# A change to a kernel

A Trainium2 kernel in raw Bass. Each change is traced through the code before it is run; then its result is given, and at the end why.

## The inputs

From the reference program:

~~~python
D_MODEL = 1024
BATCH = 1
SEQ = 256
DEPTH = 2
EPS = 1e-6
M_HEADS = 4
M_DH = D_MODEL // 8
M_W = M_HEADS * M_DH
M_CHUNK = 128
CONV_K = 4
B_HEADS = 8
B_DH = D_MODEL // 16
B_W = B_HEADS * B_DH
MOBA_BLOCK = 256
MOBA_TOPK = 3
MOBA_QCHUNK = 64
C_HEADS = 8
C_DH = D_MODEL // 16
C_VDH = 2 * C_DH
C_W = C_HEADS * C_VDH
C_QBLOCK = 128
PEER_HEADS = 8
PEER_NKEYS = 128
PEER_N = PEER_NKEYS * PEER_NKEYS
PEER_DK = 256
PEER_TOPK = 16
PEER_TOK_CHUNK = 128
IN_EVEN = 4 * M_W + 2 * M_HEADS + 3 * B_W
MIX_EVEN = M_W + B_W
IN_ODD = 4 * C_HEADS * C_DH + C_HEADS * C_VDH
N_EVEN = (DEPTH + 1) // 2
N_ODD = DEPTH // 2
DEPTH_2 = 1
HEAD_DIM = 64
MEM_LEN = 256
GRID_W = 64
NA_HEADS = D_MODEL // (2 * HEAD_DIM)
NA_WIN_ROWS = 8
NA_WIN_COLS = 16
DIL_PAIRS = ((128, 1), (512, 4), (2048, 16))
DIL_GROUPS = len(DIL_PAIRS)
DIL_HEADS_PER_GROUP = D_MODEL // (4 * HEAD_DIM)
DIL_HEADS = DIL_GROUPS * DIL_HEADS_PER_GROUP
DIL_BLOCK = 128
MEM_HEADS = 4
T5_BUCKETS = 32
T5_MAX_DIST = 1024
def setup_inputs(seed=0):
    out = dict(first_inputs(seed))
    for name, value in second_inputs(seed + 1).items():
        if name != "x":
            out[name + "_2"] = value
    return out
def setup_inputs(seed=0):
    import zlib
    import numpy as np
    out = dict(_drawn_inputs(seed))
    spreads = {}
    factors = {'norm_mix_g': 2.987,
     'ev_igate_b': 8.0,
     'ev_mnorm_g': 2.896,
     'ev_qn_g': 3.937,
     'ev_kn_g': 5.23,
     'od_qn_g': 4.071,
     'od_kn_g': 3.066,
     'g_mix_2': 2.908,
     'qk_gain_2': 3.791,
     't5_table_2': 3.173,
     'g_mem_2': 8.0,
     'b_r1_2': 50.44,
     'b_r2_2': 27.112,
     'od_onorm_g': 3.363,
     'na_rpb_2': 5.596,
     'g_ffn_2': 8.0}
    for name, (base, spread) in spreads.items():
        noise = np.random.default_rng([zlib.crc32(name.encode()), seed]).standard_normal(out[name].shape)
        drawn = base * np.exp(spread * noise) if base else spread * noise
        out[name] = jnp.asarray(drawn.astype(out[name].dtype))
    for name, factor in factors.items():
        out[name] = (out[name] * factor).astype(out[name].dtype)
    return out
~~~

## The kernel

This version passes the check below. Parts that the changes do not touch are left out, as marked.

~~~python
import math
from contextlib import ExitStack
import numpy as np
import concourse.bass as bass
from concourse import mybir
F32 = mybir.dt.float32
U32 = mybir.dt.uint32
ALU = mybir.AluOpType
ACT = mybir.ActivationFunctionType
AX = mybir.AxisListType
P = 128
D = 1024
S = 256
T = S // P
KT = D // P
EPS = 1e-6
NEG = -1e30
RING = 4
CH = 512
# ... lines 20 to 35 left out
N_EXP, N_GRP, PER_GRP = 32, 4, 8
ROW_HOMES = (4, 5, 6, 7, 2, 3, 0, 1)
MOE_RING = 6
AHEAD = 8
QUAD = 4
QUADS = N_EXP // QUAD
CAP = P // QUAD
FULL = CAP
PIECES = 12
# ... lines 45 to 84 left out
def weight_stream():
# ... lines 86 to 88 left out
    for n in (2, 3, 0, 1):
        slots.append(("ada", view("ada_w", 0, n * CH), [("part", n), ("quarters", n)]))
    vecs = [("vec", view("ada_w", l, n * CH), [("sum" if l == 0 or n >= 10 else "row", l, n)])
# ... lines 92 to 116 left out
    rows("out0", ("ev_w_out", 0), CH, ("y", CH))
    vec(4)
    for n in range(4):
        slots.append(("wq0", view("peer_wq", 0, n * CH), [("tile0", 0, 4 * n)]))
# ... lines 121 to 131 left out
    for n in range(2):
        rows("out2", ("w_out_2", 0), n * CH, ("y", n * CH))
# ... lines 134 to 137 left out
def attention_segments(stage, v):
# ... lines 139 to 142 left out
    def unit(chunk, base, parts):
        u = len(units)
        units.append(dict(chunk=chunk, base=base, n=len(parts), first=len(segs)))
        for i, (qt, kt, b, bias, val) in enumerate(parts):
            segs.append(dict(u=u, i=i, q=qt[b:b + 64, :], k=kt[b:b + 64, :], bias=bias, v=val, first=i == 0,
                             last=i == len(parts) - 1, keys=(P, S) if bias[0] == "alibi" else (S, S)))
# ... lines 149 to 173 left out
def program(nc, a, out):
    ctx = ExitStack()
    with ctx:
        ctx.enter_context(nc.allow_non_contiguous_dma(reason="small parameter columns"))
        def sb(name, shape, dt=F32):
            return ctx.enter_context(nc.sbuf_tensor(name, shape, dt))
        def sem(name):
            return ctx.enter_context(nc.semaphore(name))
        x = sb("x", [P, T, D])
        h = sb("h", [P, T, D])
        y_g2 = sb("y_g2", [P, 4 * D])
        y = y_g2[:, 0:T * D].rearrange("p (t n) -> p t n", t=T)
        g2 = y_g2[:, T * D:4 * D].rearrange("p (l n) -> p l n", l=2)
        hT = sb("hT", [P, KT, S])
        mod = sb("mod", [P, 5 * D])
        arena = sb("arena", [P, 32768])
        ring = arena[:, 0:RING * KT * CH].rearrange("p (r n) -> p r n", r=RING)
# ... lines 191 to 193 left out
        gvec = sb("gvec", [P, D])
        cst = sb("cst", [P, C_ALL])
        ada_b = sb("ada_b", [24, CH])
# ... lines 197 to 202 left out
        ada_rows = sb("ada_rows", [P, 3, CH])
# ... lines 204 to 215 left out
        ada_part = [work[:, 0:CH], work[:, CH:2 * CH]]
# ... lines 217 to 243 left out
        sp_ = ctx.enter_context(nc.psum_tensor("scores", [P, 2, 512], F32))
        tp = ctx.enter_context(nc.psum_tensor("turned", [P, 2, 512], F32))
# ... lines 246 to 361 left out
        p_in = [sem(f"p_in{i}") for i in range(AHEAD)]
        p_used = sem("p_used")
# ... lines 364 to 368 left out
        out_done = sem("out_done")
# ... lines 370 to 376 left out
        selt_moved = sem("selt_moved")
# ... lines 378 to 382 left out
        down_moved = sem("down_moved")
        scat_done = sem("scat_done")
        scat_read = sem("scat_read")
# ... lines 386 to 390 left out
        turns_of = dict(ada=(2, 0, 3, 1), vec=(2, 3), lead=(0, 1), last=(2, 3, 1, 0))
        place, before, use, taken, held = [], [], [], {}, [0] * RING
        for n, (name, _, _) in enumerate(slots):
            kind = name if name in ("ada", "vec") else "last" if name in ("in2", "out2") else "lead"
# ... lines 395 to 443 left out
        CONVS = 6
        flat_h = h[:, :, :].rearrange("p t n -> p (t n)")
        flat_y = y_g2[:, 0:T * D]
        weighed_w = [flat_y[:, CH * (i - 16):CH * (i - 15)] if i in (16, 17) else flat_h[:, CH * (i % 4):CH * (i % 4 + 1)] for i in range(VECS)]
        logits = {"moba": [work[:, CH * i:CH * (i + 1)] for i in range(4)],
                  "block2": [work[:, 0:3 * CH], flat_h[:, 0:3 * CH]]}
        turned_p = {"moba": [y[:, t, CH:2 * CH] for t in range(T)],
                    "block2": [work[:, 3 * CH:4 * CH], flat_h[:, 3 * CH:4 * CH]]}
        def logit(stage_name, sg, j, t):
# ... lines 453 to 455 left out
            c0 = CH * (j % 6 % 3)
            return slots_[j % 6 // 3][:, c0 + t * S:c0 + (t + 1) * S]
        def unit_logits(stage_name, u, t=None):
# ... lines 459 to 463 left out
            c0 = CH * (j % 6 % 3)
            both = buf[:, c0:c0 + un["n"] * CH].rearrange("p (g t n) -> p t g n", t=T, n=S)
            return both if t is None else both[:, t]
        def score_bank(j):
            return (sp_, gp)[j // 2 % 2][:, j % 2, :]
# ... lines 469 to 475 left out
        def norm_bank(stage_name, b):
            return op[:, 1, :] if stage_name == "moba" else (sp_[:, 0, :], sp_[:, 1, :], op[:, 0, :])[b]
# ... lines 478 to 518 left out
        t5_tab = flat_y[0:T5_BUCKETS, 3 * CH:3 * CH + 12]
        na_pad = tk[0:NA_HEADS * NDR, 5888:5888 + RW]
        moe_slot = [ring[:, place[len(slots) - RING + i], :] for i in range(RING)] + [zbuf[:, 0:4096], tk[:, 0:4096], arena[:, 28672:32768], y_g2[:, :]]
# ... lines 522 to 528 left out
        picked_in = zbuf[:, 6720:6784].rearrange("p (t n) -> p t n", t=T)
        w_in = zbuf[:, 7064:7128].rearrange("p (t n) -> p t n", t=T)
        picked = zbuf[:, 6800:6864].rearrange("p (t n) -> p t n", t=T)
        rank = zbuf[:, 6864:6928].rearrange("p (t n) -> p t n", t=T)
        w_over = zbuf[:, 6928:6992].rearrange("p (t n) -> p t n", t=T)
        below = zbuf[:, 6992:7056].rearrange("p (t n) -> p t n", t=T)
        over = zbuf[:, 7056:7058]
        flag = zbuf[:, 7058:7059].bitcast(U32)
        all_ones = gvec[:, 0:P]
        earlier = gvec[:, P:2 * P]
        xe = mod[:, 0:1024].rearrange("p (k n) -> p k n", k=KT)
        eout = mod[:, 1024:2048]
        selT = mod[:, 2048:2304].rearrange("p (t n) -> p t n", t=T)
        sel = mod[:, 2304:2560].rearrange("p (t n) -> p t n", t=T)
        selg = mod[:, 2560:2816].rearrange("p (t n) -> p t n", t=T)
# ... lines 544 to 549 stand in the diff
        def spill_src(j, e):
            v = w_e[j].rearrange("e (k p) n -> p e k n", p=P)
            if isinstance(e, int):
                return v[:, e, :, :]
            return v[:, bass.ds(e, 1), :, :].rearrange("p o k n -> p (o k) n")
        def piece_place(q, n):
            if isinstance(q, int) and q == 0 and n < AHEAD:
                return n
            return (n + PIECES - AHEAD) % MOE_RING
        def piece_landed(q, n):
            if isinstance(q, int) and q == 0 and n < AHEAD:
                return 16
            if piece_place(q, n) < 4:
                return q * 32 + (32 if n >= AHEAD else 16)
            return q * 32 + (16 if n >= MOE_RING else 0)
        def piece_src(q, n):
            if isinstance(q, int):
# ... lines 567 to 569 left out
        def _(sync):
# ... lines 571 to 597 left out
            def first_piece(n):
                sync.dma_start(moe_slot[n], piece_src(0, n)).then_inc(p_in[n], 16)
            def next_piece(q, n):
                r = piece_place(q, n)
                sync.dma_start(moe_slot[r], piece_src(q, n)).then_inc(p_in[r], 16)
# ... lines 603 to 606 left out
            sync.wait_ge(y_ready, 2)
            for n in range(RING, MOE_RING + 1):
                first_piece(n)
            sync.wait_ge(gemm_done, g_n)
            for n in range(2, RING):
                first_piece(n)
            sync.wait_ge(x_ready, 5 * T)
            first_piece(MOE_RING + 1)
            for n in range(AHEAD, PIECES):
                sync.wait_ge(p_used, n - AHEAD + 1)
                next_piece(0, n)
            for n in range(PIECES):
                sync.wait_ge(p_used, PIECES + n - (AHEAD if n < AHEAD - MOE_RING else MOE_RING) + 1)
                next_piece(1, n)
            with sync.Fori(2, QUADS) as q:
# ... lines 622 to 631 stand in the diff
                for s in range(MOE_RING):
                    e, j = divmod(s, 3)
                    sync.dma_start(spill_view(s, j), spill_src(j, e)).then_inc(p_in[s], 16)
                with sync.Fori(1, N_EXP // 2) as i:
                    for s in range(MOE_RING):
                        e, j = divmod(s, 3)
                        if j < 2:
                            sync.wait_ge(e_up, i * 8 + (4 * e + 2 * j + 2 - 8))
                        else:
                            sync.wait_ge(e_down, i * 8 + (4 * e + 4 - 8))
                        sync.dma_start(spill_view(s, j), spill_src(j, i * 2 + e)).then_inc(p_in[s], 16)
                sync.wait_ge(x_ready, 6 * T)
                sync.wait_ge(out_done, 16 * 2 * T)
                sync.dma_start(out[0].rearrange("(t p) n -> p t n", p=P), x[:]).then_inc(out_done, 16)
                sync.wait_ge(out_done, 16 * (2 * T + 1))
            sync.wait_ge(out_done, 16 * 2 * T)
        @block.gpsimd
        def _(pool):
# ... lines 650 to 654 left out
            def load_gain(n, src):
                if n >= 1:
                    pool.wait_ge(gvec_used, T * n)
                row = bass.AP(tensor=src.tensor, offset=src.offset, ap=[[0, P], [1, D]])
                pool.dma_start(gvec[:], row).then_inc(gvec_in, 16)
            def divide_rows(stage_name):
                units, segs = att[stage_name]
                u0 = unit_base[stage_name]
                for i, sg in enumerate(segs):
# ... lines 664 to 667 left out
                    if sg["keys"][0] == S:
                        c0 = CH * (i % 6 % 3)
                        rows = logits[stage_name][i % 6 // 3][:, c0:c0 + CH].rearrange("p (t n) -> p t n", t=T)
# ... lines 671 to 734 left out
        def _(pe):
            def project(name, part=slice(None), tile=None):
# ... lines 737 to 795 left out
            def turn_rows(rows, halves=2):
                for b in range(halves):
# ... lines 798 to 800 left out
                    for c in range(4):
                        k = 4 * b + c
                        mm = pe.transpose(tp[:, n % 2, c * P:(c + 1) * P], rows[:, k * P:(k + 1) * P], ident)
# ... lines 804 to 816 left out
            def head_spread(stage_name, i):
# ... lines 818 to 822 left out
                for half in range(2):
                    r = 32 * j + 16 * half
                    mm = pe.matmul(tp[64 * half:64 * (half + 1), i % 2, :], ident[:, r:r + 1].to_broadcast([P, 64]),
                                   norm_scale(b), start=True, stop=True)
                mm.then_inc(qk_spread, 1)
            def project_and_norm():
# ... lines 829 to 831 left out
                for m, tile, sums, spreads in steps:
                    project("in2", slice(m, m + 1), tile=tile)
# ... lines 834 to 837 left out
            def attention(stage_name):
# ... lines 839 to 850 left out
                def turn_weights(i):
# ... lines 852 to 855 left out
                    for c in range(T):
                        for t in range(T):
                            if c * P < sg["keys"][t]:
                                mm = pe.transpose(tp[:, i % 2, c * S + t * P:c * S + (t + 1) * P],
                                                  logit(stage_name, sg, i, t)[:, c * P:(c + 1) * P], ident)
                    mm.then_inc(t_done, 1)
                def sum_values(i):
# ... lines 863 to 867 left out
                    for c in range(T):
                        q0 = 0 if c * P < sg["keys"][0] else P
                        rows, c0 = sg["v"]
                        mm = pe.matmul(op[un["base"]:un["base"] + 64, sg["u"] // 2 % 2, q0:S], rows[:, c, c0:c0 + 64],
                                       turned_p[stage_name][i % 2][:, c * S + q0:(c + 1) * S],
                                       start=sg["first"] and c == 0, stop=sg["last"] and c == T - 1, skip_group_check=True)
# ... lines 874 to 883 left out
            def gates():
                for k in range(KT):
                    for part in range(2):
                        mm = pe.matmul(sp_[32 * part:32 * part + 4, part, 0:S], gate_w[:, k, 4 * part:4 * part + 4], hT[:, k, :],
                                       start=k == 0, stop=k == KT - 1)
                mm.then_inc(gates_mm, 1)
            def gate_columns():
# ... lines 891 to 893 left out
                for c, row in enumerate((G_, EM_)):
                    for t in range(T):
                        mm = pe.transpose(tp[:, 0, 4 * (2 * c + t):4 * (2 * c + t) + 4], row[:, t * P:(t + 1) * P], ident[0:4, 0:4])
                mm.then_inc(gates_t, 1)
            def mlstm():
                pe.wait_ge(silu_done, 8)
                pe.wait_ge(gates_c, 1)
                def scores(hh):
# ... lines 902 to 905 left out
                    pe.matmul(tp[:, hh % 2, 0:S], ident[0:4, hh:hh + 1].to_broadcast([4, P]), NM_,
                              start=True, stop=True).then_inc(mm_b, 1)
                    pe.matmul(sp_[:, hh % 2, 0:S], k[:, 0:P], q, start=True, stop=True)
                    pe.matmul(sp_[:, hh % 2, S:S + P], k[:, P:S], q[:, P:S], start=True, stop=True).then_inc(mm_s, 1)
# ... lines 910 to 927 left out
            def turn_keys(l):
# ... lines 929 to 932 left out
                for c in range(2):
                    mm = pe.transpose(sp_[:, 1, c * P:(c + 1) * P], keys[:, c, :], ident)
                mm.then_inc(keys_t, 1)
                pe.wait_ge(keys_m, l + 1)
            def score_first(m):
# ... lines 938 to 940 left out
                for c in range(4):
                    mm = pe.matmul(sp_[:, n % 2, c * P:(c + 1) * P], zt(4 * m + c)[:, 0:P], keysT[:, c % 2, :],
                                   start=True, stop=True)
                mm.then_inc(sub_done, 1)
            def score_part(l, t, head):
# ... lines 946 to 948 left out
                for c in range(2):
                    mm = pe.matmul(sp_[:, n % 2, c * P:(c + 1) * P], zt1[:, head % 2, c, :], keysT[:, c, :], start=True, stop=True)
                mm.then_inc(sub_done, 1)
            summed = [0]
            def sum_row(n):
# ... lines 954 to 956 left out
                for b in range(2):
                    mm = pe.matmul(op[:, b, :], diag[:, n % DIAGS, :], rowbuf[n % ROWS][:, D + b * 512:D + (b + 1) * 512],
# ... lines 959 to 971 left out
            def spread_columns():
                pe.wait_ge(ada_moved, 6)
                for m in range(4):
                    r = 32 * m
                    bank = (gp, tp)[m // 2][:, m % 2, :]
# ... lines 977 to 997 left out
            def turn_tile(src, t):
                for b in range(2):
                    for c in range(4):
                        k = 4 * b + c
                        mm = pe.transpose(tp[:, b, c * P:(c + 1) * P], src[:, t, k * P:(k + 1) * P], ident)
                    mm.then_inc(d_turned, 1)
            def part(t, p):
# ... lines 1005 to 1007 left out
                tok = slice(P, S) if t else slice(0, P)
# ... lines 1009 to 1020 left out
            def sum_squares(t, j):
                pe.wait_ge(d_sq, 4 * t + j + 1)
                pe.matmul(sp_[32 * j:32 * (j + 1), 0, :], blk[:, 48:80], soft[j % 2], start=True, stop=True).then_inc(d_sqsum, 1)
            def spread_roots(t, j):
# ... lines 1025 to 1027 left out
                for half in range(2):
                    r = 32 * j + 16 * half
                    mm = pe.matmul(tp[64 * half:64 * (half + 1), j % 2, :], ident[:, r:r + 1].to_broadcast([P, 64]), root64,
                                   start=True, stop=True)
                mm.then_inc(d_sqspread, 1)
            def head_scores(t, hh):
# ... lines 1034 to 1037 left out
                for c in range(2):
                    mm = pe.matmul(sp_[:, c, hh % 2 * S:hh % 2 * S + nk], zq[64 * c:64 * (c + 1), hh, :], zk[64 * c:64 * (c + 1), hh, 0:nk],
                                   start=True, stop=True)
                mm.then_inc(a_scored, 1)
            def head_turn(t, hh):
# ... lines 1043 to 1046 left out
                for c in range(2):
                    for u in range(t + 1):
                        i = c * (t + 1) + u
                        mm = pe.transpose(tp[:, hh % 2, i * P:(i + 1) * P], soft[n % 3][:, c * S + u * P:c * S + (u + 1) * P], ident)
# ... lines 1051 to 1135 left out
            for m in range(7):
                project("in0", slice(m, m + 1))
                if m == 0:
                    pe.wait_ge(t5_in, 16 * (NA_HEADS + 3))
                    for g in range(DIL_GROUPS):
                        mm = pe.matmul((tp if g < 2 else op)[0:DIL_HPG, g % 2, 0:TW], t5_tab[:, g * DIL_HPG:(g + 1) * DIL_HPG], t5_hot,
# ... lines 1142 to 1146 left out
                if m:
                    project("vec", slice(2 * m - 2, 2 * m))
            for i in range(len(QK["moba"])):
                head_sum("moba", i)
            project("vec", slice(12, 14))
# ... lines 1152 to 1162 left out
            project("vec", slice(14, 16))
# ... lines 1164 to 1167 left out
            for m in range(RING):
                project("wq0", slice(m, m + 1))
                if m == 0:
                    project("vec", slice(16, 18))
                pe.wait_ge(gemm_moved, group_of[phase_slots["wq0"][m], 0] + 1)
                score_first(m)
            project("vec", slice(18, 20))
# ... lines 1175 to 1198 left out
            def expert(s0, i):
                e2 = s0 // 3
                loop = [piece_landed(QUADS - 1, PIECES - 4 + r if r < 4 else r + 2) for r in range(MOE_RING)]
                for j in range(2):
                    pe.wait_ge(p_in[s0 + j], i * 16 + (loop[s0 + j] + 16))
                    w = moe_slot[s0 + j].rearrange("p (k c) -> p k c", k=KT)
                    for b in range(2):
                        if not (isinstance(i, int) and e2 == 0):
                            pe.wait_ge(e_act, i * 4 + (2 * e2 + b - 1))
                        bank = (sp_ if j == 0 else gp)[:, b, :]
# ... lines 1209 to 1214 left out
                pe.wait_ge(p_in[s0 + 2], i * 16 + (loop[s0 + 2] + 16))
                w = moe_slot[s0 + 2].rearrange("p (k c) -> p k c", k=4)
                pe.wait_ge(e_act, i * 4 + (2 * e2 + 2))
                for t in range(T):
                    for n in range(2):
                        if not (isinstance(i, int) and e2 == 0):
                            pe.wait_ge(e_acc, i * 8 + (4 * e2 + 2 * t + n - 3))
                        bank = (tp if t == 0 else op)[:, n, :]
# ... lines 1223 to 1227 left out
            pe.matmul(tp[:, 0, 0:N_EXP], earlier, picked[:, 0, :], start=True, stop=True)
            pe.matmul(tp[:, 0, N_EXP:2 * N_EXP], all_ones, picked[:, 0, :], start=True, stop=False)
            pe.matmul(tp[:, 0, N_EXP:2 * N_EXP], earlier, picked[:, 1, :], start=False, stop=True).then_inc(rank_done, 1)
            pe.wait_ge(over_ready, 1)
            pe.matmul(tp[:, 1, 0:1], all_ones, over[:, 0:1], start=True, stop=True).then_inc(over_sum, 1)
            def first(p):
                return isinstance(p, int) and p == 0
# ... lines 1235 to 1243 left out
            def up(p):
# ... lines 1245 to 1247 left out
                for j in range(2):
                    for kk in range(4):
                        n = 4 * j + kk
                        r = piece_place(p, n)
                        pe.wait_ge(p_in[r], piece_landed(p, n))
                        w = moe_slot[r].rearrange("p (e k c) -> p e k c", e=QUAD, k=2)
                        for k in range(2):
                            for e in range(QUAD):
                                c = slice(e * CAP, (e + 1) * CAP)
                                mm = pe.matmul(gp[c, j, :], xe[:, 2 * kk + k, c], w[:, e, k, :],
                                               start=kk + k == 0, stop=kk == 3 and k == 1, skip_group_check=True)
                        mm.then_inc(p_used, 1)
            def turn_hidden(p):
                pe.wait_ge(up_act, p + 1)
                for f in range(4):
                    mm = pe.transpose(gp[:, 0, f * P:(f + 1) * P], hid_rows[:, f * P:(f + 1) * P], ident)
                mm.then_inc(hid_turned, 1)
# ... lines 1265 to 1276 stand in the diff
                    if before:
                        pe.wait_ge(scat_read, p * 4 - (1 - t))
                    pe.transpose(tp[:, t, 0:P], selg[:, t, :], ident).then_inc(selt_done, 1)
            def down(p):
# ... lines 1281 to 1297 stand in the diff
            turn_sel(0, False)
            turn_hidden(0)
            gather_pair(1)
            down(0)
            with pe.Fori(1, QUADS - 1) as p:
                up(p)
                scatter(p - 1)
                turn_sel(p, True)
                turn_hidden(p)
                gather_pair(p + 1)
                down(p)
            last = QUADS - 1
            up(last)
            scatter(last - 1)
# ... lines 1312 to 1321 stand in the diff
                    expert(0, i)
                    expert(3, i)
        @block.scalar
        def _(act):
            own = [0]
            def link(ins):
                own[0] += 1
                ins.then_inc(act_own, 1)
                act.wait_ge(act_own, own[0])
            def move(name, part=slice(None), tile=None):
                for n in phase_slots[name][part]:
                    for i, grp in enumerate(slots[n][2]):
                        if tile is not None and i != tile:
                            continue
                        g = group_of[n, i]
# ... lines 1337 to 1340 left out
                        elif grp[0] == "quarters":
                            dst = mod[:, grp[1] * CH:(grp[1] + 1) * CH]
                        elif grp[0] == "sum":
                            _, l, m = grp
                            dst = mod[:, m * CH:(m + 1) * CH] if m < 10 else g2[:, l, (m - 10) * CH:(m - 9) * CH]
# ... lines 1346 to 1353 left out
                        else:
                            buf, c0 = grp[2]
                            buf = zn if buf == "zn" else y
                            if grp[0] == "rows":
                                dst = buf[:, grp[1], c0:c0 + CH]
# ... lines 1359 to 1361 left out
                        act.activation(dst, bank, ACT.Copy).then_inc(gemm_moved, 1)
# ... lines 1363 to 1366 left out
            def move_turned_rows(t, halves=2):
                for b in range(halves):
                    n = turned[0]
                    act.wait_ge(turn_done, n + 1)
                    act.activation(hT[:, 4 * b:4 * b + 4, t * P:(t + 1) * P],
                                   tp[:, n % 2, :].rearrange("p (c n) -> p c n", c=4), ACT.Copy).then_inc(turn_moved, 1)
# ... lines 1373 to 1389 left out
            def move_and_norm():
                steps = [(0, None, (0, 1), None), (1, None, (2, 3), None), (2, None, (4, 5), 0), (3, None, (6, 7), None),
                         (4, None, (8, 9), 1), (5, None, (10, 11), None), (6, 0, (), 2), (6, 1, (), None), (7, None, (), None)]
                for m, tile, squares, bank in steps:
                    move("in2", slice(m, m + 1), tile=tile)
# ... lines 1395 to 1400 left out
            def attention(stage_name):
# ... lines 1402 to 1405 left out
                for j in range(len(segs) + lag):
                    i = j - lag
                    if 0 <= i < len(segs):
# ... lines 1409 to 1413 left out
                        if q0:
                            act.activation(pt[:, 0:S], tp[:, i % 2, 0:S], ACT.Copy)
                            act.activation(pt[:, S + P:2 * S], tp[:, i % 2, S + P:2 * S], ACT.Copy).then_inc(t_moved, 1)
                        else:
                            act.activation(pt, tp[:, i % 2, :], ACT.Copy).then_inc(t_moved, 1)
                    if j < len(segs) and segs[j]["last"]:
# ... lines 1420 to 1428 left out
            def gates_in():
                act.wait_ge(gates_mm, 1)
                for part, (dst, c) in enumerate(((I_, 0), (F_, 1))):
                    ins = act.activation(dst, sp_[32 * part:32 * part + 4, part, 0:S], ACT.Identity,
# ... lines 1433 to 1441 left out
            def move_gates():
                act.wait_ge(gates_t, 1)
                act.activation(small[:, 0:16], tp[:, 0, 0:16], ACT.Copy).then_inc(gates_c, 1)
# ... lines 1445 to 1457 left out
            def move_keys(l):
                act.wait_ge(keys_t, l + 1)
                act.activation(keysT, sp_[:, 1, 0:S].rearrange("p (c n) -> p c n", c=2), ACT.Copy).then_inc(keys_m, 1)
            def move_scores(l, t, head):
# ... lines 1462 to 1466 left out
                act.activation(sub[:, head:head + w, :, :], sp_[:, n % 2, 0:w * S].rearrange("p (u c n) -> p u c n", u=w, c=2),
                               ACT.Copy).then_inc(sub_moved, 1)
# ... lines 1469 to 1473 left out
            def weigh_row(n):
# ... lines 1475 to 1479 left out
                link(act.activation(coef[:, c:c + 1], gelu[:, c:c + 1], ACT.Copy, scale=gate[:, c:c + 1]))
                if n >= DIAGS:
                    act.wait_ge(vsum, n - DIAGS + 1)
                act.activation(diag[:, n % DIAGS, :], ident, ACT.Copy, scale=coef[:, c:c + 1]).then_inc(diag_ready, 1)
# ... lines 1484 to 1492 left out
            def first_layer_rows():
                for s in range(2, 110):
# ... lines 1495 to 1499 left out
                    if s >= 26 and (s - 26) % 4 == 0 and (s - 26) // 4 < 6:
                        i = (s - 26) // 4
                        act.wait_ge(ada_spread, i + 1)
                        act.activation(mod[:, (4 + i) * CH:(5 + i) * CH], gp[:, i % 2, :], ACT.Copy).then_inc(ada_moved, 1)
                    if s == 51:
                        act.wait_ge(modc_mm, 1)
                        for m in range(4):
                            ins = act.activation(modc[:, 4 * m:4 * m + 4], (gp, tp)[m // 2][:, m % 2, 0:4], ACT.Copy)
# ... lines 1508 to 1514 left out
            def move_turned_tile(t, first, shifted):
                for b in range(2):
                    act.wait_ge(d_turned, first + b + 1)
                    dst = hT[:, 4 * b:4 * b + 4, t * P:(t + 1) * P]
                    if not shifted:
                        act.activation(dst, tp[:, b, :].rearrange("p (c n) -> p c n", c=4), ACT.Copy).then_inc(d_hT, 1)
                        continue
                    act.wait_ge(modc_ready, 1)
                    for c in range(4):
                        k = 4 * b + c
                        ins = act.activation(dst[:, c, :], tp[:, b, c * P:(c + 1) * P], ACT.Identity,
                                             scale=modc[:, KT + k:KT + k + 1], bias=modc[:, k:k + 1])
                    ins.then_inc(d_hT, 1)
            def move_part(t, p):
                q = q_of(t, p)
                tok = slice(t * P, (t + 1) * P)
# ... lines 1531 to 1533 left out
                if p < 4:
                    ins = act.activation(zq[:, 2 * p:2 * p + 2, :], pair, ACT.Copy)
                elif p < 8:
                    ins = act.activation(zk[:, 2 * (p - 4):2 * (p - 4) + 2, tok], pair, ACT.Copy)
                elif p < IN1:
                    ins = act.activation(zv[:, t, S * (p - 8):S * (p - 7)], src, ACT.Copy)
                elif p < IN1 + OUT1:
                    ins = act.activation(y[:, t, S * (p - IN1):S * (p - IN1 + 1)], src, ACT.Copy)
                else:
                    ins = act.activation(zt1[:, p % 2, :, :], pair, ACT.Copy)
# ... lines 1544 to 1550 left out
            def second_layer(t):
                base = SLOTS * (t + 1)
                for s in range(2, 110):
# ... lines 1554 to 1564 left out
                    if s == 27:
                        act.wait_ge(d_sqsum, 4 * t + 4)
                        act.activation(root64, sp_[:, 0, :], ACT.Sqrt, scale=1.0 / 64, bias=eps[:, 0:1]).then_inc(d_sqroot, 1)
# ... lines 1568 to 1577 left out
                    if 42 <= s < 42 + 2 * C_HEADS and s % 2 == 0:
# ... lines 1579 to 1584 left out
                        act.activation(softT[hh % 2][:, 0:w], tp[:, hh % 2, 0:w], ACT.Copy).then_inc(a_moved, 1)
# ... lines 1586 to 1602 left out
            def memory_rows():
# ... lines 1604 to 1610 left out
                act.activation(zt2(22), gp[:, 0, :], ACT.Copy).then_inc(d_moved, 1)
                rows_to(THIRD + 52)
                act.wait_ge(d_mm, q_of(T, 2))
                act.activation(memv, gp[:, 1, :].rearrange("p (t n) -> p t n", t=T), ACT.Copy).then_inc(d_moved, 1)
# ... lines 1615 to 1623 left out
            for m in range(7):
                move("in0", slice(m, m + 1))
# ... lines 1626 to 1631 left out
                if m:
                    move("vec", slice(2 * m - 2, 2 * m))
# ... lines 1634 to 1637 left out
            move("vec", slice(12, 14))
# ... lines 1639 to 1643 left out
            move("vec", slice(14, 16))
# ... lines 1645 to 1648 left out
            for m in range(RING):
                move("wq0", slice(m, m + 1))
                if m == 0:
                    move("vec", slice(16, 18))
                move_scores(0, 0, 2 * m)
            move("vec", slice(18, 20))
# ... lines 1655 to 1673 left out
            def expert(e2, i):
                for b in range(2):
                    act.wait_ge(e_up, i * 8 + (4 * e2 + b + 1))
                    if not (isinstance(i, int) and e2 == 0):
                        act.wait_ge(e_act, i * 4 + (2 * e2 + b - 1))
                    act.activation(uT[:, 2 * b:2 * b + 2, :], sp_[:, b, :].rearrange("p (c n) -> p c n", c=2),
                                   ACT.Silu).then_inc(e_sig, 1)
            def move_pair(p):
                act.wait_ge(gath_done, p + 1)
                act.activation(xe, op[:, :, :].rearrange("p b (k n) -> p (b k) n", n=P), ACT.Copy).then_inc(xe_moved, 1)
            def silu(p):
                act.wait_ge(p_used, p * PIECES + 8)
                act.activation(hid_rows, gp[:, 0, :], ACT.Silu).then_inc(up_silu, 1)
            def move_hidden(p):
                act.wait_ge(hid_turned, p + 1)
                act.activation(hid, gp[:, 0, :].rearrange("p (f n) -> p f n", f=4), ACT.Copy).then_inc(hid_moved, 1)
            def move_sel(p):
# ... lines 1691 to 1696 stand in the diff
            move_pair(0)
            silu(0)
            move_sel(0)
            move_hidden(0)
            move_pair(1)
            move_down(0)
            with act.Fori(1, QUADS - 1) as p:
                silu(p)
                move_sel(p)
                move_hidden(p)
                move_pair(p + 1)
                move_down(p)
            last = QUADS - 1
# ... lines 1710 to 1716 stand in the diff
                with act.Fori(1, N_EXP // 2) as i:
                    expert(0, i)
                    expert(1, i)
        @block.vector
        def _(v):
            own = [0]
            def link(ins):
                own[0] += 1
                ins.then_inc(dve, 1)
                v.wait_ge(dve, own[0])
            def input_norm():
                for t in range(T):
                    link(v.tensor_tensor_reduce(h[:, t, :], x[:, t, :], x[:, t, :], 1.0, 0.0, ALU.mult, ALU.add,
                                                small[:, 60 + t:61 + t]))
                v.tensor_scalar(small[:, 60:62], small[:, 60:62], 1.0 / D, EPS, ALU.mult, ALU.add).then_inc(sumsq, 1)
# ... lines 1732 to 1738 left out
                for half in range(2):
                    c = slice(half * CH, (half + 1) * CH)
# ... lines 1741 to 1745 left out
                for half in range(2):
                    c = slice(half * CH, (half + 1) * CH)
# ... lines 1748 to 1752 left out
            def modrow(i):
                return mod[:, i * D:(i + 1) * D]
# ... lines 1755 to 1757 left out
            def head_scales(stage_name):
                q = QK[stage_name]
                n0 = qk_base[stage_name]
                for i, (c, g) in enumerate(q):
# ... lines 1762 to 1764 left out
                    v.scalar_tensor_tensor(out=zt2(c), in0=zt2(c), scalar=gains[:, g:g + 1], in1=tp[:, i % 2, :],
                                           op0=ALU.mult, op1=ALU.mult).then_inc(qk_done, 1)
            def attention(stage_name):
# ... lines 1768 to 1772 left out
                for j in range(len(segs) + lag + 2):
                    if stage_name == "moba" and j == len(segs):
                        mlstm_scale()
                    if j < len(segs):
# ... lines 1777 to 1791 left out
                        if sg["last"]:
# ... lines 1793 to 1804 left out
                    if 0 <= i < len(segs) and segs[i]["last"]:
# ... lines 1806 to 1810 left out
                    if i >= 0 and segs[i]["last"] and segs[i]["u"] % 2 == 1:
# ... lines 1812 to 1815 left out
            def weigh(i):
# ... lines 1817 to 1819 left out
                acc = weighed_w[i]
# ... lines 1821 to 1823 left out
                link(v.tensor_scalar(acc, w[:, 0, :], cact[:, 0:1], None, ALU.mult))
                link(v.scalar_tensor_tensor(out=acc[0:24, :], in0=ada_b[:, :], scalar=ident[0:24, 12 * l + m:12 * l + m + 1],
                                            in1=acc[0:24, :], op0=ALU.mult, op1=ALU.add))
                for k in range(1, KT):
                    ins = v.scalar_tensor_tensor(out=acc, in0=w[:, k, :], scalar=cact[:, k:k + 1], in1=acc, op0=ALU.mult, op1=ALU.add)
# ... lines 1829 to 1831 left out
            def weigh_and_gate():
                def convolve(c):
                    acc = work[:, (c % CONVS) * S:(c % CONVS + 1) * S]
                    if c >= CONVS:
                        v.wait_ge(silu_done, c - CONVS + 1)
                    link(v.tensor_scalar(acc, zt(c), convw[:, c, 3:4], None, ALU.mult))
                    for tap in (2, 1, 0):
                        s = 3 - tap
                        ins = v.scalar_tensor_tensor(out=acc[:, s:S], in0=zt(c)[:, 0:S - s], scalar=convw[:, c, tap:tap + 1],
                                                     in1=acc[:, s:S], op0=ALU.mult, op1=ALU.add)
# ... lines 1842 to 1850 left out
                for g in range(DIL_GROUPS):
                    ins = v.tensor_tensor(t5_mask[:, g * TW:(g + 1) * TW], t5_mask[:, g * TW:(g + 1) * TW],
                                          (tp if g < 2 else op)[0:DIL_HPG, g % 2, 0:TW], ALU.add)
# ... lines 1854 to 1875 left out
            def mlstm():
# ... lines 1877 to 1879 left out
                def log_weights(hh):
                    arg = ml_arg[:, hh % 2, :]
                    v.wait_ge(mm_b, hh + 1)
                    v.tensor_tensor(arg[:, 0:S], maskT, tp[:, hh % 2, 0:S], ALU.add)
                    v.tensor_tensor(arg[:, S:S + P], maskT[:, 0:P], tp[:, hh % 2, P:S], ALU.add).then_inc(mm_arg, 1)
                def weights(hh):
# ... lines 1886 to 1891 left out
                    v.scalar_tensor_tensor(out=pt, in0=sp_[:, hh % 2, 0:384], scalar=M_DH ** -0.5, in1=arg,
# ... lines 1893 to 1952 left out
            def pick_round(rows, best, where, r):
                part = slice(8 * r, 8 * r + 8)
# ... lines 1955 to 2007 left out
            def dot_row(n):
# ... lines 2009 to 2013 left out
                v.tensor_tensor_reduce(y[:, t, :], rowbuf[n % ROWS][:, 0:D], h[:, t, :], 1.0, 0.0, ALU.mult, ALU.add,
# ... lines 2015 to 2054 left out
            def sum_of_squares(t):
                link(v.tensor_tensor_reduce(h[:, t, :], x[:, t, :], x[:, t, :], 1.0, 0.0, ALU.mult, ALU.add, small[:, 20:21]))
                v.tensor_scalar(small[:, 20:21], small[:, 20:21], 1.0 / D, EPS, ALU.mult, ALU.add).then_inc(d_sumsq, 1)
            def bias_max(t, hh):
# ... lines 2059 to 2065 left out
                link(v.scalar_tensor_tensor(out=dst, in0=dist[:, (1 - t) * P:(1 - t) * P + nk].unsqueeze(1).to_broadcast([P, 2, nk]),
                                            scalar=-slope(hh), in1=sp_[:, :, hh % 2 * S:hh % 2 * S + nk],
# ... lines 2068 to 2080 left out
            def second_layer(t):
                base = SLOTS * (t + 1)
                for s in range(2, 109):
# ... lines 2084 to 2094 left out
                    if s in (34, 35, 36, 37):
# ... lines 2096 to 2099 left out
                        v.scalar_tensor_tensor(out=z, in0=z, scalar=gains[:, g:g + 1],
                                               in1=tp[:, j % 2, :].rearrange("p (c n) -> p c n", c=4),
# ... lines 2102 to 2151 left out
            def memory_rows():
# ... lines 2153 to 2160 left out
                v.tensor_scalar(small[:, 60:62], small[:, 60:62], 1.0 / D, EPS, ALU.mult, ALU.add).then_inc(sumsq, 1)
# ... lines 2162 to 2301 left out
            link(v.tensor_copy(flat[0], tp[:, 0, 0:2 * N_EXP]))
# ... lines 2303 to 2305 left out
            v.tensor_reduce(over[:, 0:1], tmp.rearrange("p t g n -> p (t g n)"), AX.X, ALU.add).then_inc(over_ready, 1)
            link(v.tensor_tensor(flat[6], flat[3], flat[1], ALU.mult))
            def select(p):
                for e2 in range(QUAD):
                    for t in range(T):
                        def at(q):
                            return q[:, t, p * QUAD + e2:p * QUAD + e2 + 1] if isinstance(p, int) else q[:, t, bass.ds(p * QUAD + e2, 1)]
                        c = slice(e2 * CAP, (e2 + 1) * CAP)
                        v.tensor_scalar(sel[:, t, c], iota_cap, at(rank), at(picked_in), ALU.is_equal, ALU.mult)
                        ins = v.tensor_scalar(selg[:, t, c], iota_cap, at(rank), at(w_in), ALU.is_equal, ALU.mult)
                ins.then_inc(sel_ready, 1)
            def take_up(p):
                v.wait_ge(up_silu, p + 1)
                v.tensor_tensor(hid_rows, hid_rows, gp[:, 1, :], ALU.mult).then_inc(up_act, 1)
            def add_pair(p):
# ... lines 2321 to 2328 stand in the diff
                select(p)
            select(0)
            v.tensor_tensor(flat[4], flat[3], flat[6], ALU.subtract)
            v.wait_ge(over_sum, 1)
            v.tensor_copy(flag, tp[:, 1, 0:1]).then_inc(flag_ready, 1)
            take_up(0)
            next_select(1)
            with v.Fori(1, QUADS - 1) as p:
                take_up(p)
                add_pair(p - 1)
                next_select(p + 1)
# ... lines 2340 to 2346 stand in the diff
                    v.wait_ge(e_up, i * 8 + (4 * e2 + 2 + b + 1))
                    if not (isinstance(i, int) and e2 == 0) and b == 0:
                        v.wait_ge(e_down, i * 8 + 4 * e2)
                    v.tensor_tensor(aT[:, 2 * b:2 * b + 2, :], uT[:, 2 * b:2 * b + 2, :],
                                    gp[:, b, :].rearrange("p (c n) -> p c n", c=2), ALU.mult).then_inc(e_act, 1)
                for t in range(T):
                    if isinstance(i, int):
                        col = w_over[:, t, e2:e2 + 1]
                    else:
                        col = w_over[:, t, bass.ds(i * 2 + e2, 1)]
                    for n in range(2):
                        v.wait_ge(e_down, i * 8 + (4 * e2 + 2 * t + n + 1))
# ... lines 2359 to 2365 stand in the diff
                v.wait_ge(e_acc, 4)
                expert(1, 0)
                with v.Fori(1, N_EXP // 2) as i:
                    v.wait_ge(e_acc, i * 8)
                    expert(0, i)
                    v.wait_ge(e_acc, i * 8 + 4)
                    expert(1, i)
                v.wait_ge(e_acc, 4 * N_EXP)
            v.sem_inc(x_ready, T)
_INS = ["x", "ada_b", "norm_mix_g", "norm_ffn_g", "ev_mnorm_g",
        "od_lam", "od_onorm_g", "peer_keys", "mem_2", "g_mix_2", "na_rpb_2", "t5_table_2", "g_mem_2", "g_ffn_2",
        "b_r1_2", "b_r2_2", "w1_2", "w3_2", "w2_2"]
def kernel(**inputs):
    import numpy as _np
    import concourse.bacc as _bacc
# ... lines 2381 to 2393 left out
    qk = _np.asarray(inputs["qk_gain_2"])[0].reshape(6, 64)
    cols = [_np.asarray(inputs[k])[0] for k in ("ev_qn_g", "ev_kn_g", "od_qn_g", "od_kn_g")] + list(qk)
    col = _np.stack(cols, axis=1)
    gate_b = _np.zeros((P, 2), _np.float32)
    gate_b[0:4, 0] = _np.asarray(inputs["ev_igate_b"])[0]
    gate_b[32:36, 1] = _np.asarray(inputs["ev_fgate_b"])[0]
    routers = _np.concatenate([_np.asarray(inputs["w_r1_2"])[0], _np.asarray(inputs["w_r2_2"])[0]], axis=1)
    def columns(w):
        return _np.asarray(w).reshape(KT, P, -1).transpose(1, 0, 2).reshape(P, -1)
    give("cst", _np.concatenate([
        cst, columns(inputs["c"][0]), _np.concatenate([col, col], axis=0), columns(inputs["norm_mix_g"][1]),
        _np.asarray(inputs["ev_conv_w"])[0].reshape(4, 8, 128).transpose(2, 1, 0).reshape(P, 32),
        columns(_np.asarray(inputs["ev_w_in"])[0][:, 2048:2056]), gate_b, columns(routers)], axis=1).astype(_np.float32))
    def lines(w):
        return w.reshape(-1, P, w.shape[1]).transpose(1, 0, 2).reshape(P, -1)
    give("w_slots", _np.stack([lines(_np.asarray(inputs[name])[l][:, c0:c0 + CH]) for _, (name, l, c0), _ in weight_stream()]))
# ... lines 2410 to 2416 stand in the diff
    program(nc, args, out)
    r = _run(nc, [arrays], core_ids=[0])
    return r.results[0]["out_0_dram"]
~~~

## The check

Each version is built for the chip and then run in the instruction-level simulator with its race detector on. The run must end, and the outputs must be finite and agree with the reference within bounds. A version can fail by a data race, a semaphore race, a deadlock, NaN or inf, wrong values, a read of memory that it has not written, or a refusal by the build. The simulator fills memory that was never written with NaN and refuses most reads of bytes that still belong to an earlier tile.

## Change 1, to the kernel above

~~~diff
--- before.py
+++ after.py
@@ -544,6 +544,8 @@
         hid = mod[:, 2816:3328].rearrange("p (f n) -> p f n", f=4)
         hid_rows = mod[:, 3328:3840]
         block = ctx.enter_context(nc.Block())
+        def piece_bank(n, t):
+            return (tp, op)[n % 2][:, t, n // 2 * S:(n // 2 + 1) * S]
         w_e = [a["w1_2"][0], a["w3_2"][0], a["w2_2"][0]]
         def spill_view(s, j):
             return moe_slot[s].rearrange("p (k c) -> p k c", k=KT if j < 2 else 4)
@@ -622,10 +624,10 @@
                 for n in range(PIECES):
                     sync.wait_ge(p_used, q * PIECES + (n - MOE_RING + 1))
                     next_piece(q, n)
-            for n in range(2 * T):
-                c = slice(n % 2 * CH, (n % 2 + 1) * CH)
-                sync.wait_ge(scat_read, 4 * (QUADS - 1) + n + 1)
-                sync.dma_start(out[0, n // 2 * P:(n // 2 + 1) * P, c], x[:, n // 2, c]).then_inc(out_done, 16)
+            for n in range(4):
+                sync.wait_ge(scat_read, 4 * (QUADS - 1) + 2 * n + 2)
+                sync.dma_start(out[0][:, n * S:(n + 1) * S].rearrange("(t p) n -> p t n", p=P),
+                               x[:, :, n * S:(n + 1) * S]).then_inc(out_done, 16)
             sync.wait_ge(flag_ready, 1)
             with sync.If(sync.value_load(flag[0:1, 0:1], min_val=0, max_val=2 * S) > 0):
                 sync.wait_ge(p_used, PIECES * QUADS)
@@ -1265,12 +1267,19 @@
             def scatter(p):
                 pe.wait_ge(down_moved, p + 1)
                 pe.wait_ge(selt_moved, p * 2 + 2)
-                apart = isinstance(p, int) and p == QUADS - 1
                 for n in range(4):
-                    if n >= 2 and not apart:
+                    if n >= 2:
                         pe.wait_ge(scat_read, p * 4 + (n - 1))
-                    pe.matmul((op if apart and n >= 2 else tp)[:, n % 2, :], selT[:, n // 2, :], eout[:, (n % 2) * 512:(n % 2 + 1) * 512],
+                    pe.matmul(tp[:, n % 2, :], selT[:, n // 2, :], eout[:, (n % 2) * 512:(n % 2 + 1) * 512],
                               start=True, stop=True).then_inc(scat_done, 1)
+            def scatter_piece(n):
+                pe.wait_ge(down_moved, QUADS + n)
+                if n == 0:
+                    pe.wait_ge(selt_moved, QUADS * 2)
+                for t in range(T):
+                    if n >= 2:
+                        pe.wait_ge(scat_read, 4 * (QUADS - 1) + 2 * (n - 2) + t + 1)
+                    pe.matmul(piece_bank(n, t), selT[:, t, :], eout[:, n * S:(n + 1) * S], start=True, stop=True).then_inc(scat_done, 1)
             def turn_sel(p, before):
                 pe.wait_ge(sel_ready, p + 1)
                 for t in range(T):
@@ -1281,17 +1290,18 @@
                 pe.wait_ge(hid_moved, p + 1)
                 if not first(p):
                     pe.wait_ge(down_moved, p)
-                for f in range(4):
-                    n = 8 + f
-                    r = piece_place(p, n)
-                    pe.wait_ge(p_in[r], piece_landed(p, n))
-                    w = moe_slot[r].rearrange("p (e c) -> p e c", e=QUAD)
-                    for b in range(2):
+                for b in range(4):
+                    r = piece_place(p, 8 + b)
+                    pe.wait_ge(p_in[r], piece_landed(p, 8 + b))
+                    w = moe_slot[r].rearrange("p (e f c) -> p e f c", e=QUAD, f=4)
+                    for f in range(4):
                         for e in range(QUAD):
                             c = slice(e * CAP, (e + 1) * CAP)
-                            mm = pe.matmul(sp_[c, b, :], hid[:, f, c], w[:, e, b * 512:(b + 1) * 512],
+                            mm = pe.matmul(sp_[c, b // 2, b % 2 * S:(b % 2 + 1) * S], hid[:, f, c], w[:, e, f, :],
                                            start=f == 0, stop=f == 3, skip_group_check=True)
                     mm.then_inc(p_used, 1)
+                    if isinstance(p, int) and p == QUADS - 1:
+                        scatter_piece(b)
             gather_pair(0)
             up(0)
             pe.wait_ge(flag_ready, 1)
@@ -1312,10 +1322,9 @@
             turn_sel(last, True)
             turn_hidden(last)
             down(last)
-            scatter(last)
             with pe.If(pe.value_load(flag[0:1, 0:1], min_val=0, max_val=2 * S) > 0):
-                pe.wait_ge(scat_read, 4 * QUADS)
-                pe.wait_ge(down_moved, QUADS)
+                pe.wait_ge(scat_read, 4 * QUADS + 4)
+                pe.wait_ge(down_moved, QUADS + 3)
                 expert(0, 0)
                 expert(3, 0)
                 with pe.Fori(1, N_EXP // 2) as i:
@@ -1691,6 +1700,10 @@
                 for t in range(T):
                     act.wait_ge(selt_done, p * 2 + (t + 1))
                     act.activation(selT[:, t, :], tp[:, t, 0:P], ACT.Copy).then_inc(selt_moved, 1)
+            def move_last():
+                for n in range(4):
+                    act.wait_ge(p_used, PIECES * QUADS - 3 + n)
+                    act.activation(eout[:, n * S:(n + 1) * S], sp_[:, n // 2, n % 2 * S:(n % 2 + 1) * S], ACT.Copy).then_inc(down_moved, 1)
             def move_down(p):
                 act.wait_ge(p_used, p * PIECES + PIECES)
                 act.activation(eout, sp_[:, :, :].rearrange("p b n -> p (b n)"), ACT.Copy).then_inc(down_moved, 1)
@@ -1710,7 +1723,7 @@
             silu(last)
             move_sel(last)
             move_hidden(last)
-            move_down(last)
+            move_last()
             with act.If(act.value_load(flag[0:1, 0:1], min_val=0, max_val=2 * S) > 0):
                 expert(0, 0)
                 expert(1, 0)
@@ -2321,8 +2334,13 @@
                 for n in range(4):
                     v.wait_ge(scat_done, p * 4 + (n + 1))
                     acc = x[:, n // 2, (n % 2) * 512:(n % 2 + 1) * 512]
-                    apart = isinstance(p, int) and p == QUADS - 1 and n >= 2
-                    v.tensor_tensor(acc, acc, (op if apart else tp)[:, n % 2, :], ALU.add).then_inc(scat_read, 1)
+                    v.tensor_tensor(acc, acc, tp[:, n % 2, :], ALU.add).then_inc(scat_read, 1)
+            def add_last():
+                for n in range(4):
+                    for t in range(T):
+                        v.wait_ge(scat_done, 4 * (QUADS - 1) + 2 * n + t + 1)
+                        acc = x[:, t, n * S:(n + 1) * S]
+                        v.tensor_tensor(acc, acc, piece_bank(n, t), ALU.add).then_inc(scat_read, 1)
             def next_select(p):
                 v.wait_ge(gath_done, p)
                 v.wait_ge(selt_done, p * 2)
@@ -2340,7 +2358,7 @@
             last = QUADS - 1
             take_up(last)
             add_pair(last - 1)
-            add_pair(last)
+            add_last()
             def expert(e2, i):
                 for b in range(2):
                     v.wait_ge(e_sig, i * 4 + (2 * e2 + b + 1))
@@ -2359,7 +2377,7 @@
                         bank = (tp if t == 0 else op)[:, n, :]
                         acc = x[:, t, n * 512:(n + 1) * 512]
                         v.scalar_tensor_tensor(out=acc, in0=bank, scalar=col, in1=acc, op0=ALU.mult, op1=ALU.add).then_inc(e_acc, 1)
-            v.wait_ge(scat_read, 4 * QUADS)
+            v.wait_ge(scat_read, 4 * QUADS + 4)
             with v.If(v.value_load(flag[0:1, 0:1], min_val=0, max_val=2 * S) > 0):
                 v.wait_ge(out_done, 16 * 2 * T)
                 expert(0, 0)
@@ -2410,7 +2428,7 @@
     give("w_parts", _np.stack([lines(_np.asarray(inputs[name])[l][:, c0:c0 + S]) for name, l, c0 in part_stream()]))
     w1, w3, w2 = (_np.asarray(inputs[k])[0] for k in ("w1_2", "w3_2", "w2_2"))
     ups = [w.reshape(QUADS, QUAD, 4, 2, P, 512).transpose(0, 2, 4, 1, 3, 5).reshape(QUADS, 4, P, KT * CH) for w in (w1, w3)]
-    down = w2.reshape(QUADS, QUAD, 4, P, D).transpose(0, 2, 3, 1, 4).reshape(QUADS, 4, P, KT * CH)
+    down = w2.reshape(QUADS, QUAD, 4, P, 4, S).transpose(0, 4, 3, 1, 2, 5).reshape(QUADS, 4, P, KT * CH)
     give("moe_pieces", _np.concatenate(ups + [down], axis=1))
     give("peer_uv", _np.concatenate([_np.asarray(inputs["peer_u"]), _np.asarray(inputs["peer_v"])], axis=2))
     out = nc.dram_tensor("out_0_dram", (1, S, D), _mybir.dt.float32, kind="ExternalOutput").ap()
~~~

### Trace

1. The diff in order.
- New `piece_bank(n, t)`: `tp` for even n, `op` for odd n, bank t, half n // 2.
- Sync output loop: four DMAs, each of 256 columns and both row tiles, on `scat_read` and `out_done`.
- PE `scatter`: the `apart` branch goes. New `scatter_piece` touches `selT`, `eout`, `piece_bank`, `down_moved`, `selt_moved`, `scat_read`, `scat_done`.
- PE `down`: each piece becomes a 256-column slab holding all f. It writes one half of an `sp_` bank and calls `scatter_piece(b)` in the last pass.
- PE tail: `scatter(last)` removed, thresholds in the `If` raised.
- ACT: `move_last` replaces `move_down(last)`.
- DVE: `add_last` replaces `add_pair(last)`, and the final wait is raised.
- Host: `w2` packed in a new order.

2. Does the host packing match the kernel's view? The `w2` reshape has axes (q, e, f, p, b, s) with sizes 8, 4, 4, 128, 4, 256. `transpose(0, 4, 3, 1, 2, 5)` gives (q, b, p, e, f, s), flattened to 4*4*256 = 4096 per row. The kernel takes `"p (e f c) -> p e f c", e=QUAD, f=4`, so c = 256, on a 4096-wide slot. Element (e, f, c) of piece b is w2 of expert e, hidden row f*128+p, column b*256+c. The stationary operand `hid[:, f, c]` holds hidden block f for 32 slots, so the contraction matches. The spill path reads `w_e` directly and is unaffected by the packing.

3. Accumulation in `down`. For b=0, f runs 0..3 and e runs 0..3 into `sp_[32e:32e+32, 0, 0:256]`, `start=f == 0`. Each e owns one quadrant, so four open groups sit in four separate quadrants. Can b=1, in the same bank, harm b=0? Its first matmul clears the written bits of bank 0 in that quadrant. The PSUM page says only bits are cleared and data stays, and the b=0 group has already ended with f=3. No later matmul adds into columns 0:256 in that pass. For b=2 and 3 the bank is 1. After b=3 all 1024 columns are in the order that `move_down` flattens: bank 0 half 0, half 1, bank 1 half 0, half 1. Correct values for middle passes.

4. Counts in middle passes. One `p_used` per piece, on the last matmul of the piece, so four from `down` and eight from `up`, 12 as before. The refill wait `q * PIECES + (n - MOE_RING + 1)` still means that a piece's reads are complete, since matmuls complete in program order. At p=3, `down` waits `down_moved` 3, so sp_ has been copied by `move_down(2)` before b=0 overwrites it.

5. Last pass, ACT against PE on `sp_`. Before the last pass, `p_used` is 84 and `down_moved` is 7. Piece b brings `p_used` to 84+8+b+1 = 93+b. `move_last` waits `PIECES * QUADS - 3 + n` = 93+n, so n=0 reads bank 0 half 0 exactly after piece 0. Could PE then be writing piece 1 into bank 0, the same bank and quadrants? That would be a collision. PE runs `scatter_piece(0)` first, and `pe.wait_ge(down_moved, QUADS + n)` asks for 8, which is that ACT copy's completion. Likewise piece 1 leads to a wait for 9 before anything else, piece 2 for 10 and piece 3 for 11. The PE queue cannot pass these waits to a later matmul, so no write to `sp_` overlaps an ACT read.

6. `eout` hazards. `move_last` n=0 overwrites columns 0:256, which `scatter(6)` reads. PE issued `scatter(6)` before `down(7)`, and `p_used` 93 comes from a later matmul, so those reads are finished. The other pieces write disjoint columns, and each is read only after its own `down_moved`. That covers both directions.

7. `scatter_piece` banks. n=0: `tp` banks 0 and 1, columns 0:256. Earlier users of `tp`: `scatter(6)` outputs, read by `add_pair(6)` up to `scat_read` 28, and the `selg` transposes. `turn_sel(7, True)` waits `p * 4 - (1 - t)` = 27, 28. `selt_moved` 16 = 7*2+2 shows both ACT copies out of `tp` done. Free.
n=1: `op`. Its visible last reader is `move_pair(7)`, which stands before `move_last` on the ACT queue, a strict FIFO. `scatter_piece(1)` waits for `down_moved` 9, from a later ACT instruction. The opening wait of `up` is left out; the ACT order is enough here.
n=2: `tp` columns 256:512, the same banks DVE reads for n=0. The waits are 28+0+t+1 = 29 and 30, the DVE reads of (0,0) and (0,1). n=3 waits 31 and 32, the reads of `op` banks 0 and 1. While PE writes `tp` bank 0 half 1, DVE can only be in `op` or idle.

8. DVE counts. `scat_done` is 28 after seven scatters. `add_last` waits 28+2n+t+1: 29, 30, then 31..36, matching PE's order of n then t. DVE reads bank t only after that matmul; the next write into that bank waits for the matching `scat_read`. Can DVE be reading `tp` bank 1 while PE writes `tp` bank 0? Those are different banks, so no conflict. Is the earlier `x` write by `add_pair(6)` ordered? PE's wait for `scat_read` 28 precedes `scatter_piece`, and DVE waits its `scat_done`. Each `tensor_tensor` has one PSUM input, the other in SBUF, [128, 256] each: legal.

9. Deadlock check. Piece 0 → ACT copy → `scatter_piece(0)` → piece 1. For n=2 PE waits for DVE additions of n=0, whose inputs PE has already issued. DVE precedes them by `take_up(7)` and `add_pair(6)`, both fed earlier. Piece DMAs for the last pass wait at most `p_used` 84+6 = 90, reached during `up`. No cycle.

10. Output. Sync waits 28+2n+2 = 30, 32, 34, 36, so both row tiles of 256 columns are added. DRAM `out[0][:, n*S:(n+1)*S]` viewed `p t n` is [128, 2, 256], matching `x[:, :, ...]`; partition is dim 0 on the SBUF side. Four completions give 64 = `16 * 2 * T`, the value all later waits use, and only the full total is awaited. DVE writes other columns of `x` meanwhile.

11. Tails. `scat_read` ends at 28+8 = 36 = `4 * QUADS + 4`; `down_moved` ends at 7+4 = 11 = `QUADS + 3`. The spill experts therefore start with sp_, tp and op drained. The removed `scatter(last)` took its waits with it, and `scatter_piece` restates both (`down_moved`, `selt_moved`).

12. Weighing. No fault was found. The riskiest access is ACT's read of `sp_` bank 0 half 0 next to piece 1's writes into the same bank, closed by `pe.wait_ge(down_moved, QUADS + n)`. The `start` bit clearing between halves is harmless, since each group ends before the next begins. The forecast is that the version passes.

Verdict before the run: it passes the check (chance of passing: 94 in 100).

### Result

The version passed the check. It also gave the right result on a Trainium2 chip.

## Why change 1 passed

A near version failed with a data race:

~~~text
PsumBankConflict: PSUM bank conflict (core 0): PE WRITE(turned) and the earlier DVE READ(turned) both use PSUM bank 4, partitions 0-31, and nothing orders them: the earlier instruction is DVE instruction #2893 and engine PE is only synchronized with DVE instructions through #2892.
Prior Instruction I-17615 : DVE TensorTensor wait:S[scat_done]>=29 out=[dt.float32@x_set:[[2048, 128], [1, 256]]] in=[dt.float32@x_set:[[2048, 128], [1, 256]], dt.float32@turned_set:[[1024, 128], [1, 256]]] op=AluOpType.add  update:S[scat_read]++1
[cut]
~~~

From that version to this one:

~~~diff
--- before.py
+++ after.py
@@ -1278,4 +1278,6 @@
                     pe.wait_ge(selt_moved, QUADS * 2)
                 for t in range(T):
+                    if n >= 2:
+                        pe.wait_ge(scat_read, 4 * (QUADS - 1) + 2 * (n - 2) + t + 1)
                     pe.matmul(piece_bank(n, t), selT[:, t, :], eout[:, n * S:(n + 1) * S], start=True, stop=True).then_inc(scat_done, 1)
             def turn_sel(p, before):
~~~

The sharpest risk is reuse of the `tp` and `op` banks. `piece_bank` sends pieces 0 and 2 to `tp`, in different halves of the same two banks, and pieces 1 and 3 to `op`. Piece 2's matmul therefore writes a bank that `add_last` may still be reading for piece 0. Disjoint columns do not help: the PSUM page of the Trainium skill says accesses to one bank and quadrant collide whichever columns they touch.

The order comes from `pe.wait_ge(scat_read, 4 * (QUADS - 1) + 2 * (n - 2) + t + 1)`. For n=2 it asks for 29 and 30, for n=3 for 31 and 32, each one the addition that read that very bank.

The near version lacks these lines. Its message names a DVE add with `S[scat_done]>=29`, 256 columns wide, which is `add_last` at n=0, t=0. The PE write is likely piece 2 at t=0. PE was synchronized only through #2892, one instruction short; that is likely the last add of `add_pair(last - 1)`, covered by the 28 in `turn_sel(last, True)`. The remaining wait, `down_moved`, orders PE after ACT's copy and says nothing of DVE.

In `sp_`, the same kind of conflict is closed by `pe.wait_ge(down_moved, QUADS + n)` before the next piece. A version without it was not run.

The trace in hindsight. The forecast was right. Steps 7 and 8 decided it, with the waits 29 to 32 matched to DVE's reads.

Step 7 is false in "DVE can only be in `op` or idle": the wait for 29 covers only the read of bank 0, so DVE may still be reading `tp` bank 1 for n=0, t=1. Step 8 gives the true reason, a different bank. Step 10 is false in "the value all later waits use": inside the `If`, after its own extra output DMA, the sync queue waits for `16 * (2 * T + 1)` = 80; the other later waits use 64.

The pass leaves no doubt open about the `w2` packing or the `sp_` halves. Step 7 did not rest on the left-out opening of `up`, since ACT's order covers `op`.

To carry over. When one PSUM output is split into pieces that share a bank, and another engine reads each piece as soon as it is written, check that each later write waits for the read of the earlier piece in that bank, even where the columns differ; here the wait on ACT's copy (`down_moved`) does not give that order.
